# A change to a kernel

A Trainium2 kernel in Tile. Each change is traced through the code before it is run; then its result is given, and at the end why.

## The inputs

From the reference program:

~~~python
D_MODEL = 1024
BATCH = 1
SEQ = 1024
DEPTH = 1
HEAD_DIM = 64
N_HEADS = D_MODEL // HEAD_DIM
N_FOX_HEADS = N_HEADS // 2
N_SB_HEADS = N_HEADS - N_FOX_HEADS
FOX_WIDTH = N_FOX_HEADS * HEAD_DIM
SB_WIDTH = N_SB_HEADS * HEAD_DIM
MIX_WIDTH = FOX_WIDTH + SB_WIDTH
IN_COLS = 3 * FOX_WIDTH + N_FOX_HEADS + 3 * SB_WIDTH
D_FF = ((8 * D_MODEL // 3 + 127) // 128) * 128
CONV_WIDTH = 3
BLOCK_Q = 128
EPS = 1e-6
kernel_name = "hybrid_fox_stickbreaking_convffn"
_drawn_inputs = setup_inputs
def setup_inputs(seed: int = 0) -> dict:
    key = jax.random.key(seed)
    ks = jax.random.split(key, 13)
    f32 = jnp.float32
    x = jax.random.normal(ks[0], (BATCH, SEQ, D_MODEL), f32)
    attn_norm_g = 1.0 + 0.05 * jax.random.normal(ks[1], (DEPTH, D_MODEL), f32)
    w_in = jax.random.normal(ks[2], (DEPTH, D_MODEL, IN_COLS), f32) * D_MODEL ** -0.5
    forget_bias = (jnp.linspace(1.0, 6.0, N_FOX_HEADS, dtype=f32)[None, :]
                   + 0.1 * jax.random.normal(ks[3], (DEPTH, N_FOX_HEADS), f32))
    fox_out_g = 1.0 + 0.05 * jax.random.normal(ks[4], (DEPTH, FOX_WIDTH), f32)
    sb_out_g = 1.0 + 0.05 * jax.random.normal(ks[5], (DEPTH, SB_WIDTH), f32)
    w_out = jax.random.normal(ks[6], (DEPTH, MIX_WIDTH, D_MODEL), f32) * MIX_WIDTH ** -0.5
    ffn_norm_g = 1.0 + 0.05 * jax.random.normal(ks[7], (DEPTH, D_MODEL), f32)
    w_up = jax.random.normal(ks[8], (DEPTH, D_MODEL, 2 * D_FF), f32) * D_MODEL ** -0.5
    conv_w = jax.random.normal(ks[9], (DEPTH, CONV_WIDTH, 2 * D_FF), f32) * CONV_WIDTH ** -0.5
    conv_b = 0.02 * jax.random.normal(ks[10], (DEPTH, 2 * D_FF), f32)
    w_down = jax.random.normal(ks[11], (DEPTH, D_FF, D_MODEL), f32) * D_FF ** -0.5
    final_norm_g = 1.0 + 0.05 * jax.random.normal(ks[12], (D_MODEL,), f32)
    return {"x": x, "attn_norm_g": attn_norm_g, "w_in": w_in, "forget_bias": forget_bias,
            "fox_out_g": fox_out_g, "sb_out_g": sb_out_g, "w_out": w_out,
            "ffn_norm_g": ffn_norm_g, "w_up": w_up, "conv_w": conv_w, "conv_b": conv_b,
            "w_down": w_down, "final_norm_g": final_norm_g}
def setup_inputs(seed=0):
    import zlib
    import numpy as np
    out = dict(_drawn_inputs(seed))
    spreads = {}
    factors = {'conv_b': 5.135}
    for name, (base, spread) in spreads.items():
        noise = np.random.default_rng([zlib.crc32(name.encode()), seed]).standard_normal(out[name].shape)
        drawn = base * np.exp(spread * noise) if base else spread * noise
        out[name] = __import__('jax').numpy.asarray(drawn.astype(out[name].dtype))
    for name, factor in factors.items():
        out[name] = (out[name] * factor).astype(out[name].dtype)
    return out
~~~

## The kernel

This version passes the check below. Parts that the changes do not touch are left out, as marked.

~~~python
from contextlib import ExitStack
from functools import partial
import concourse.bass as bass
import concourse.tile as tile
from concourse import mybir
from concourse.masks import make_identity
from concourse._compat import with_exitstack
F32 = mybir.dt.float32
F32R = mybir.dt.float32r
BF16 = mybir.dt.bfloat16
AF = mybir.ActivationFunctionType
ALU = mybir.AluOpType
PSUM = bass.MemoryType.PSUM
DRAM = bass.MemoryType.DRAM
P = 128
D = 1024
T = 1024
KT = D // P
TB = T // P
NPAIR = 8
NFOX = 4
DFF = 2816
NJ = DFF // P
NPRE = 3
KN = (4, 3, 3)
NCH = len(KN)
PLAIN = 2 * sum(KN)
EPS = 1e-6
NEG = -1.0e30
SCALE = 0.125
CHUNKS = {
# ... lines 32 to 40 left out
C_GA, C_GO, C_GF, C_GL, C_CB, C_CW = 0, 8, 16, 24, 32, 32 + 2 * NJ
NCOL = 32 + 8 * NJ
PORD = ("a11", "s2", "a22", "a12", "s1", "s3", "s4")
PORD_D = ("a11", "a22", "s1", "s2", "a12", "s4", "s3")
ONTO = {"s2": "a11", "s4": "s1", "s3": "a11"}
LO_UP = ("s3", "s1")
LO_FIRST = ("a11", "a22", "a12")
ORDER, ORDER_LAST = (0, 1, 3, 2), (0, 1, 3, 2)
LAG, LEAD, RATE, PAUSE, TRC = 3, 40.0, 1.327, 12.0, 0.67
UA = 3
PARTS = ((0, 512), (512, 256), (768, 256))
NORM_AT = ((1, 3), (2, 3), (3, 0))
ROWS_AT = ((1, 6), (2, 6), (3, 1))
FINISH_AT = ((3, 0), (3, 1), (3, 3))
POOL_ROWS = (1, 3, 5, 7)
def f32(ap):
    return ap.bitcast(F32)
@with_exitstack
def layer(ctx, tc, xT, wqk, wv0, wv, wout, wup, wdn, cols, fbias, yT):
    nc = tc.nc
    act = nc.scalar.activation
    ctx.enter_context(tc.manual_schedule(engines={mybir.EngineType.SP}))
    const = ctx.enter_context(tc.tile_pool(name="const", bufs=1))
    dram = ctx.enter_context(tc.tile_pool(name="dram", bufs=1, space=DRAM))
    wraw = ctx.enter_context(tc.tile_pool(name="wraw", bufs=2, side="right"))
    wspl = ctx.enter_context(tc.tile_pool(name="wspl", bufs=3, side="right"))
    ident = const.tile([P, P], F32, name="ident")
    identb = const.tile([P, P], BF16, name="identb")
    ones = const.tile([P, 1], F32, name="ones")
    mask_f = const.tile([P, P], BF16, name="mask_f")
    mask_s = const.tile([P, P], BF16, name="mask_s")
    def constants():
        make_identity(nc, ident)
        nc.vector.tensor_copy(identb, ident)
        nc.vector.memset(ones, 1.0)
        maskw = stg.tile([P, P], F32, name="maskw", tag="full")
        nc.gpsimd.memset(maskw, 0.0)
        nc.gpsimd.affine_select(maskw, maskw, pattern=[[-1, P]], compare_op=ALU.is_ge,
                                fill=NEG, base=0, channel_multiplier=1)
        nc.vector.tensor_copy(mask_f, maskw)
        nc.gpsimd.affine_select(maskw, maskw, pattern=[[-1, P]], compare_op=ALU.is_ge,
                                fill=NEG, base=-1, channel_multiplier=1)
        nc.vector.tensor_copy(mask_s, maskw)
    warm = const.tile([P, 1], F32, name="warm")
    nc.vector.memset(warm, 0.0)
    act(warm, warm, AF.Square)
    col = const.tile([P, NCOL], F32, name="col")
    nc.scalar.dma_start(col, cols)
    fb = const.tile([P, 8], F32, name="fb")
    nc.scalar.dma_start(fb, fbias.to_broadcast([P, 8]))
    rst = const.tile([P, TB], F32, name="rst")
    rg = [const.tile([P, TB], F32, name=f"rg{g}") for g in range(2)]
    ss = [const.tile([P, TB], F32, name=f"ss{g}") for g in range(2)]
    def gcol(base, k):
        return col[:, base + k:base + k + 1]
    wq = []
    class W:
        def __init__(self, src, n, pieces=4, act=False):
            self.act = act
            self.src, self.n, self.pieces, self.done = src, n, pieces, 0
            self.raw = self.hi = self.lo = None
            self.pool, self.tag, self.own = wspl, "w", False
            self.index = len(wq)
            wq.append(self)
        def dma(self, a=0, b=None):
            if self.raw is None:
                self.raw = wraw.tile([P, 1056], F32, name="wraw")
            elif a == 0:
                return
            b = b or self.n
            nc.sync.dma_start(self.raw[:, a:b], self.src[:, a:b])
        def split(self, upto):
            if self.done == 0 and upto > 0:
                self.dma()
                self.hi = self.pool.tile([P, self.n if self.own else 1056], F32R, name=self.tag + "h")
                self.lo = self.pool.tile([P, self.n if self.own else 1056], F32R, name=self.tag + "l")
            while self.done < upto:
# ... lines 118 to 124 left out
                self.done += 1
        def get(self):
            self.split(self.pieces)
            return self.hi, self.lo
        def ahead(self, frac):
            for d in (1, 2):
                if self.index + d < len(wq):
                    n = wq[self.index + d]
                    n.dma()
                    if d == 1:
                        n.split(min(n.pieces, int(frac * n.pieces + 0.01)))
    def mm3(ps, ah, al, bh, bl, start, stop, more=False):
        nc.tensor.matmul(ps, ah, bh, start=start, stop=False, skip_group_check=more)
        nc.tensor.matmul(ps, ah, bl, start=False, stop=False, skip_group_check=more)
        nc.tensor.matmul(ps, al, bh, start=False, stop=stop, skip_group_check=more)
    small = ctx.enter_context(tc.tile_pool(name="small", bufs=4))
    def rsqrt_mean(out, ssum, n, width):
        v = small.tile([P, TB], F32, name="rs_v")[:, :n]
        s = small.tile([P, TB], F32, name="rs_s")[:, :n]
        nc.vector.tensor_scalar(v, ssum, 1.0 / width, EPS, ALU.mult, ALU.add)
        act(s, v, AF.Sqrt)
        nc.vector.reciprocal(s, s)
        t = small.tile([P, TB], F32, name="rs_t")[:, :n]
        nc.vector.tensor_tensor(t, s, s, ALU.mult)
        nc.vector.tensor_tensor(t, t, v, ALU.mult)
        nc.vector.tensor_scalar(t, t, -0.5, 1.5, ALU.mult, ALU.add)
        nc.vector.tensor_tensor(out, s, t, ALU.mult)
    def col_sums(ps, sq, ntb):
        for tb in range(ntb):
            nc.tensor.matmul(ps[:, tb:tb + 1], sq[:, tb * P:(tb + 1) * P], ones,
                             start=True, stop=True)
    def spread(ps, r, tb0, n):
        for j in range(n):
            nc.tensor.transpose(ps[:, j * P:(j + 1) * P],
                                r[:, tb0 + j:tb0 + j + 1].to_broadcast([P, P]), ident)
    def flat(ap):
        return ap.rearrange("p k c -> p (k c)")
    w_qk, w_v, w_o, w_up = {}, {}, {}, {}
    for p in range(NPAIR):
        if p and p % 2 == 0:
            for kh in range(2):
                w_v[p + kh] = W(flat(wv[p // 2 - 1, kh]), 1024)
# ... lines 167 to 178 left out
    ps_p = ctx.enter_context(tc.tile_pool(name="ps_p", bufs=2, space=PSUM))
    qkd = [dram.tile([2, P, T], F32, name=f"qkd{u}") for u in range(2 * NPAIR)]
    vd = [dram.tile([2, T, 2, P], F32, name=f"vd{j}") for j in range(NPAIR // 2)]
    od = [dram.tile([P, T], F32, name=f"od{p}") for p in range(NPAIR)]
    nfd = dram.tile([8, T], F32, name="nfd")
    x2d = [[dram.tile([P, 512], F32, name=f"x2d{m}_{c}") for c in range(2)] for m in range(KT)]
    x2f = [[dram.tile([P, 512], F32, name=f"x2f{m}_{c}") for c in range(2)] for m in range(KT)]
    td = [[dram.tile([P, 512], F32, name=f"td{p}_{i}") for i in range(7)] for p in range(NJ // 2)]
    xpool = ExitStack()
    xgp = xpool.enter_context(tc.tile_pool(name="xgp", bufs=1, side="right"))
    xh = [xgp.tile([P, T], F32R, name=f"xh{k}") for k in range(KT)]
    xl = [xgp.tile([P, T], F32R, name=f"xl{k}") for k in range(KT)]
    attn = ExitStack()
    stg = ctx.enter_context(tc.tile_pool(name="stg", bufs=2))
    rbc = const.tile([P, T], F32, name="rbc")
    qks = ExitStack()
    vsp = qks.enter_context(tc.tile_pool(name="vsp", bufs=3))
    def evac_qk(u, c, ps, pool=None):
        pool = pool or stg
        full = pool.tile([P, 512], F32, name="full")
        nc.vector.scalar_tensor_tensor(full, ps, SCALE if u % 2 == 0 else 1.0,
                                       rbc[:, c * 512:(c + 1) * 512], op0=ALU.mult, op1=ALU.mult)
        hl = pool.tile([P, 2, 512], F32R, name="hl")
        nc.scalar.copy(hl[:, 0, :], full)
        eng = nc.gpsimd if pool is stg else nc.vector
        eng.tensor_tensor(hl[:, 1, :], full, f32(hl[:, 0, :]), ALU.subtract)
        nc.sync.dma_start(qkd[u][:, :, c * 512:(c + 1) * 512].rearrange("h p t -> p h t"), f32(hl))
    def wslice(t, k, n=P):
        return t[:, k * n:(k + 1) * n]
    def qk_unit(u):
        w = w_qk[u]
        box = {}
        def step(c, k):
            if k == 0:
                box[c] = ps_p.tile([P, 512], F32, name="pj")
            wh, wl = w.get()
            sl = slice(c * 512, (c + 1) * 512)
            mm3(box[c], wslice(wh, k), wslice(wl, k), xh[k][:, sl], xl[k][:, sl],
                k == 0, k == KT - 1)
            w.ahead((c * KT + k + 1) / (2 * KT))
            if k == KT - 1:
                evac_qk(u, c, box[c])
# ... lines 221 to 223 left out
    yf = const.tile([P, TB, 8], F32, name="yf")
    def v_quarter(j):
        n = 264 if j == 0 else 256
        box = {}
        def step(tb, k0):
            if k0 == 0:
                box[tb] = ps_p.tile([P, 512], F32, name="pj")
            ps = box[tb]
            sl = slice(tb * P, (tb + 1) * P)
            for k in range(k0, k0 + 2):
                wh, wl = w_v[2 * j + k // 4].get()
                h = wslice(wh, k % 4, n)
                l = wslice(wl, k % 4, n)
                nc.tensor.matmul(ps[:, :n], xh[k][:, sl], h, start=(k == 0), stop=False)
                nc.tensor.matmul(ps[:, :n], xh[k][:, sl], l, start=False, stop=False)
                nc.tensor.matmul(ps[:, :n], xl[k][:, sl], h, start=False, stop=(k == KT - 1))
            if tb > 0:
                w_v[2 * j + 1].ahead((tb * KT + k0 + 2 - KT) / (TB * KT - KT))
            if k0 < KT - 2:
                return
            vs = vsp.tile([P, 2, 4, 64], F32R, name="vs")
# ... lines 245 to 258 left out
    def forget_gate():
        def t(name):
            return small.tile([P, TB * 8], F32, name=name, bufs=1)
# ... lines 262 to 274 left out
    def forget_scan(pool, nm):
        l = fgt["l"]
        nf = stg.tile([8, T], F32, name="nf", tag="hl")
        for c2 in range(2):
            ps = pool.tile([P, 512], F32, name=nm)
# ... lines 280 to 282 left out
            lt = stg.tile([8, 512], F32, name="lt", tag="full")
# ... lines 284 to 287 left out
    with tc.tile_pool(name="ps_0", bufs=6, space=PSUM) as ps0, \
            tc.tile_pool(name="st0", bufs=4) as st0:
        sqa = st0.tile([P, T], F32, name="sqa", bufs=1)
        psq = {}
        xr = []
        for k in range(KT):
            xr.append(st0.tile([P, T], F32, name=f"xr{k}", bufs=1))
# ... lines 295 to 303 left out
        for k in range(KT):
# ... lines 305 to 312 left out
            else:
                sq = st0.tile([P, T], F32, name="sq", bufs=2)
# ... lines 315 to 319 left out
        for k in range(KT):
            if k == KT - 1:
                pss = ps0.tile([P, 512], F32, name="p0")
                col_sums(pss, sqa, TB)
                rsqrt_mean(rst, pss[:, :TB], TB, D)
            for u in range(2):
                wh, wl = w_qk[u].get()
                for c in range(2):
                    if k == 0:
                        psq[u, c] = ps0.tile([P, 512], F32, name="p0")
# ... lines 330 to 334 left out
        for c in range(2):
            pb = ps0.tile([P, 512], F32, name="p0")
# ... lines 337 to 341 left out
    fp = qks.enter_context(tc.tile_pool(name="fp", bufs=2))
    qkp = qks.enter_context(tc.tile_pool(name="qkp", bufs=2))
    vp = qks.enter_context(tc.tile_pool(name="vp", bufs=2))
    bcp = attn.enter_context(tc.tile_pool(name="bcp", bufs=1))
    ptp = attn.enter_context(tc.tile_pool(name="ptp", bufs=2))
    pp = attn.enter_context(tc.tile_pool(name="pp", bufs=4))
    op = attn.enter_context(tc.tile_pool(name="op", bufs=1))
    ps_s = attn.enter_context(tc.tile_pool(name="ps_s", bufs=3, space=PSUM))
    ps_t = attn.enter_context(tc.tile_pool(name="ps_t", bufs=2, space=PSUM))
    ps_o = attn.enter_context(tc.tile_pool(name="ps_o", bufs=1, space=PSUM))
    NQ = 2
    oacc = bcp.tile([P, T], F32, name="oacc")
    qi = []
    ptl = [[bcp.tile([P, 512], F32R, name=f"pt{n}{i}") for n in "hl"] for i in range(2)]
# ... lines 356 to 362 left out
    def defer(n, f):
        pend.append([n, f])
    def tick():
        run = []
        for e in pend:
            e[0] -= 1
            if e[0] < 0:
                run.append(e)
        for e in run:
            pend.remove(e)
            e[1]()
    def load_head(p, hb):
        while fill["ready"] < p:
            step_fill()
        h0 = hb * 64
        q = qkp.tile([P, T], F32R, name="q")
        kh = qkp.tile([P, T], F32R, name="kh")
        kl = qkp.tile([P, T], F32R, name="kl")
        nc.sync.dma_start(f32(q), qkd[2 * p][:, h0:h0 + 64, :])
        for s, t in enumerate((kh, kl)):
            for r in (0, 64):
                nc.sync.dma_start(f32(t[r:r + 64]), qkd[2 * p + 1][s, h0:h0 + 64, :])
        heads[p, hb] = [q, kh, kl, None, None]
    def load_v(p, hb):
        vt = vp.tile([P, TB, P], F32R, name="vt")
        nc.sync.dma_start(f32(vt), vd[p // 2][p % 2, :, hb, :].rearrange("(b t) c -> t b c", t=P))
        heads[p, hb][3] = vt
        if p < NFOX:
            fbt = fp.tile([P, T + 1], F32, name="fbt")[:, :T]
            hd = 2 * p + hb
            nc.sync.dma_start(fbt, nfd[hd:hd + 1, :].to_broadcast([P, T]))
            heads[p, hb][4] = fbt
        if hb == 0:
            heads["o", p] = op.tile([P, T], F32, name="ot")
    def score(p, hb, i, ws):
# ... lines 398 to 400 left out
        w = pp.tile([P, T], F32, name="w")
        ws[i] = w
        m = None
        if not fox:
            if len(qi) < NQ:
                qi.append(fp.tile([P, T + 1], F32, name="fbt"))
# ... lines 407 to 409 left out
        for c0, cn in CHUNKS[i]:
            s = ps_s.tile([P, 512], F32, name="s")
            qb = q[:, i * P:(i + 1) * P]
            diag = c0 <= i * P < c0 + cn
            nc.tensor.matmul(s[:, :cn], qb, kh[:, c0:c0 + cn], start=True, stop=False)
            nc.tensor.matmul(s[:, :cn], qb, kl[:, c0:c0 + cn], start=False, stop=not diag)
            if diag:
                o = i * P - c0
                nc.tensor.matmul(s[:, o:o + P], identb, mask_f if fox else mask_s,
                                 start=False, stop=True)
            un = min(cn, n - c0)
            if fox:
                m2 = small.tile([P, 1], F32, name="m")
                nc.vector.tensor_tensor_reduce(
                    out=w[:, c0:c0 + un], in0=s[:, :un], in1=fbt[:, c0:c0 + un], scale=-1.0,
                    scalar=3.0e38 if m is None else m, op0=ALU.add, op1=ALU.min, accum_out=m2)
                m = m2
            else:
                act(qt[:, T - n + c0:T - n + c0 + un], s[:, :un], AF.Sigmoid, scale=-1.0)
                act(w[:, c0:c0 + un], s[:, :un], AF.Sigmoid)
        if fox:
            l = small.tile([P, 1], F32, name="l")
            act(w[:, :n], w[:, :n], AF.Exp, scale=-1.0, bias=m, accum_out=l)
            def rest():
                nc.vector.reciprocal(l, l)
                nc.gpsimd.tensor_scalar(w[:, :n], w[:, :n], l, 1.0, ALU.mult, ALU.mult)
        else:
            def rest():
                rev = slice(T - 1, T - n - 1 if n < T else None, -1)
                nc.vector.tensor_tensor_scan(qt[:, rev], qt[:, rev], qt[:, rev], 1.0, ALU.mult, ALU.bypass)
                nc.gpsimd.tensor_tensor(w[:, :n], w[:, :n], qt[:, T - n + 1:T + 1], ALU.mult)
        defer(0, rest)
    def trans(g, mm, ws, box):
        last = mm == g
        z = P if last else 0
        tp = ps_t.tile([P, 512], F32, name="tp")
        for a, kb in enumerate((2 * mm + 1, 2 * mm)):
            for b in range(2):
                if kb > 2 * g + b:
                    continue
                nc.tensor.transpose(tp[:, a * 256 + b * P:a * 256 + (b + 1) * P],
                                    ws[2 * g + b][:, kb * P:(kb + 1) * P], ident)
        if last:
            ph, pl = ptl[count[1] % 2]
            count[1] += 1
        else:
            ph = ptp.tile([P, 512], F32R, name="ph")
            pl = ptp.tile([P, 512], F32R, name="pl")
# ... lines 458 to 460 left out
    def pv(p, hb, g, mm, box):
        vt = heads[p, hb][3]
        if mm == 0:
            box["o"] = ps_o.tile([P, 256], F32, name="o")
        o = box["o"]
        ph, pl = box[mm]
        for a, kb in enumerate((2 * mm + 1, 2 * mm)):
            sl = slice(a * 256, (a + 1) * 256)
            nc.tensor.matmul(o, vt[:, kb, :], ph[:, sl], start=(mm == 0 and a == 0), stop=False)
            nc.tensor.matmul(o, vt[:, kb, :], pl[:, sl], start=False, stop=(mm == g and a == 1))
        if mm == g:
            h0 = hb * 64
            r, r2 = slice(h0, h0 + 64), slice(64 - h0, 128 - h0)
            ot = heads["o", p]
            def fold():
                tm = op.tile([P, 256], F32, name="tm")
                nc.vector.tensor_copy(tm[r], o[r2])
                nc.vector.tensor_tensor(ot[r, g * 256:(g + 1) * 256], o[r], tm[r], ALU.add)
            defer(0, fold)
    def finish(p):
        ot = heads["o", p]
        g = 0 if p < NFOX else 1
        def go():
# ... lines 484 to 490 left out
            sq = pp.tile([P, T], F32, name="osq", tag="w")
# ... lines 492 to 495 left out
            if p == NFOX - 1:
                defer(12, partial(sums, oacc, ps_p, "pj"))
            elif p == NPAIR - 1:
                fill["sums"] = partial(sums, oacc)
        def sums(sq, pool, nm):
            pss = pool.tile([P, 512], F32, name=nm)
            col_sums(pss, sq, TB)
            rsqrt_mean(rg[g], pss[:, :TB], TB, D // 2)
        defer(0, go)
    def attention_stream():
        hs = [(p, hb) for p in range(NPAIR) for hb in range(2)]
        prev = []
        yield 0, partial(load_v, 0, 0)
        for n, (p, hb) in enumerate(hs):
            ws = {}
            order = ORDER_LAST if n == len(hs) - 1 else ORDER
            for gi, g in enumerate(order):
                if gi == 1 and n + 1 < len(hs):
                    yield 0, partial(load_head, *hs[n + 1])
                    yield 0, partial(load_v, *hs[n + 1])
# ... lines 516 to 523 left out
                for mm in range(g + 1):
                    prev.append(pvs[mm])
                    prev += tr[mm + LAG:mm + LAG + 1]
                if n == len(hs) - 1:
                    if gi == 1:
                        prev += [(0, partial(load_og, 4)), (0, partial(load_og, 5))]
# ... lines 530 to 536 left out
    def group_spread(g, dst, pool, nm):
        for c in range(2):
            pb = pool.tile([P, 512], F32, name=nm)
            spread(pb, rg[g], 4 * c, 4)
            nc.scalar.copy(dst[:, c * 512:(c + 1) * 512], pb)
    def load_og(p, last=False):
        if p == NPAIR - 1:
            raw = heads["o", p]
        else:
            raw = stg.tile([P, T], F32, name="oraw", tag="hl")
            nc.sync.dma_start(raw, od[p])
        pool = fill["ogp"] if p < NFOX else fill["ogs"]
        hi = pool.tile([P, T], F32R, name=f"ogh{p}")
        lo = pool.tile([P, T], F32R, name=f"ogl{p}")
        act(hi, raw, AF.Copy, scale=gcol(C_GO, p))
        nc.vector.scalar_tensor_tensor(lo, raw, gcol(C_GO, p), f32(hi), op0=ALU.mult, op1=ALU.subtract)
        fill["og"][p] = (hi, lo)
    def open_out():
        xpool.close()
        fill["ogs"] = osx.enter_context(tc.tile_pool(name="ogs", bufs=1, side="right"))
        fill["ogp"] = ogf.enter_context(tc.tile_pool(name="ogp", bufs=1, side="right"))
        group_spread(0, rbc, ps_p, "pj")
        fill["og"] = {}
        for p in range(4):
            load_og(p)
    def out_step(part, m, c, k, ps):
        og = fill["og"]
        sl = slice(c * 512, (c + 1) * 512)
        w = w_o[part, m // 2]
        wh, wl = w.get()
        kk = (m % 2) * 4 + k
        oh, ol = og[k if part == 0 else 4 + k]
        mm3(ps, wslice(wh, kk), wslice(wl, kk), oh[:, sl], ol[:, sl], k == 0, k == 3)
        return w, sl
    def fox_out():
        box = {}
        def step(m, c, k):
            if c == 0 and k == 0:
                box["x"] = stg.tile([P, T], F32, name="xin", tag="hl")
                nc.sync.dma_start(box["x"], xT[m * P:(m + 1) * P, :])
            if k == 0:
                box["p"] = ps_p.tile([P, 512], F32, name="pj")
            w, sl = out_step(0, m, c, k, box["p"])
            w.ahead(((m % 2) * 8 + c * 4 + k + 1) / 16)
            if k == 3:
                t = stg.tile([P, 512], F32, name="t1", tag="full")
# ... lines 583 to 589 left out
    def fill_stream():
        yield from v_quarter(0)
        yield 0, forget_gate
        for p in range(1, NPAIR):
# ... lines 594 to 596 left out
            if p == 1:
                yield 0, partial(forget_scan, ps_p, "pj")
            yield from qk_unit(2 * p + 1)
            yield 0, partial(fill.__setitem__, "ready", p)
        yield 0, open_out
        yield PAUSE, lambda: None
        yield from fox_out()
    fs = fill_stream()
    tf = ta = 0.0
    def step_fill():
        nonlocal tf
        nxt = next(fs, None)
        if nxt is None:
            return False
        tf += nxt[0]
        nxt[1]()
        return True
    def fill_to(t):
        while tf < t and step_fill():
            pass
    fill_to(10.0)
# ... lines 618 to 627 left out
    for m in range(2):
        box[m] = ps_p.tile([P, 512], F32, name="pj")
    for k in range(4):
        out_step(1, 0, 0, k, box[0])
    w_o[1, 0].ahead(0.5)
    fill["sums"](ps_t, "tp")
    for k in range(4):
        out_step(1, 1, 0, k, box[1])
    w_o[1, 0].ahead(1.0)
    group_spread(1, rbc, ps_s, "s")
    attn.close()
    qks.close()
    ogf.close()
    x2x = ExitStack()
    b1p = ctx.enter_context(tc.tile_pool(name="b1p", bufs=1))
    sp_ = ctx.enter_context(tc.tile_pool(name="sp_", bufs=1))
    x2p = x2x.enter_context(tc.tile_pool(name="x2p", bufs=1))
    ps_u = ctx.enter_context(tc.tile_pool(name="ps_u", bufs=6, space=PSUM))
    def halves(pool, name):
        return [[pool.tile([P, 512], F32R, name=f"{name}{n}{k}") for n in "hl"] for k in range(4)]
    b11, b21 = halves(b1p, "b11"), halves(b1p, "b21")
    x2 = {}
    def load_x2(m, c):
        x2[m, c] = x2p.tile([P, 512], F32, name=f"x2_{m}_{c}")
        nc.sync.dma_start(x2[m, c], x2d[m][c])
    for m in range(4):
        load_x2(m, 0)
    turn = [0]
    def bank():
        turn[0] += 1
        if (turn[0] - 1) % 8 < 6:
            return ps_u.tile([P, 512], F32, name="u")
        return ps_p.tile([P, 512], F32, name="pj")
    def norm_cols(sqs, n):
        pn = bank()
        for tb in range(n):
            for i, sq in enumerate(sqs):
                nc.tensor.matmul(pn[:, tb:tb + 1], sq[:, tb * P:(tb + 1) * P], ones,
                                 start=(i == 0), stop=(i == len(sqs) - 1))
        rr = small.tile([P, TB], F32, name="rr")
        rsqrt_mean(rr[:, :n], pn[:, :n], n, D)
        return rr
    def norm_rows(rr, n, dst):
        pb = bank()
        spread(pb, rr, 0, n)
        nc.scalar.copy(dst, pb[:, :n * P])
    def split(dst, src, eng=None):
        nc.scalar.copy(dst[0], src)
        (eng or nc.vector).tensor_tensor(dst[1], src, f32(dst[0]), ALU.subtract)
    def normed(k, c):
        t = x2[k, c]
        nc.vector.scalar_tensor_tensor(t, t, gcol(C_GF, k), rbc[:, c * 512:(c + 1) * 512],
                                       op0=ALU.mult, op1=ALU.mult)
        return t
    sqs = {}
    for c in range(2):
        sl = slice(c * 512, (c + 1) * 512)
        for m in range(KT):
            if (m, c) not in x2:
                load_x2(m, c)
            if c == 0:
                if m + 4 < KT and (m + 4, 0) not in x2:
                    load_x2(m + 4, 0)
                if m >= 4:
                    for q in (2 * m - 8, 2 * m - 7):
                        load_x2(q, 1)
            if c == 0 and m < 2:
                ps = box[m]
            else:
                ps = bank()
                for k in range(4):
                    w, _ = out_step(1 + c, m, c, k, ps)
                    w.ahead(((m % 2) * 4 + k + 1) / 8)
            t = stg.tile([P, 512], F32, name="t1", tag="full")
# ... lines 702 to 704 left out
            if m == 0:
                if c == 1:
                    rr = norm_cols(sqs[0], 4)
                sqa = x2p.tile([P, 512], F32, name="sqa")
                act(sqa, x2[m, c], AF.Square)
            else:
                sq = stg.tile([P, 512], F32, name="sq", tag="hl")
                act(sq, x2[m, c], AF.Square)
                if m < KT - 1:
                    nc.gpsimd.tensor_tensor(sqa, sqa, sq, ALU.add)
                else:
                    sqs[c] = (sqa, sq)
            if c == 1:
                if m == 1:
                    norm_rows(rr, 4, rbc[:, :512])
                elif m > 1:
                    for k in (m - 2,) if m < 6 else (2 * m - 8, 2 * m - 7):
                        f = normed(k, 0)
                        split(b11[k] if k < 4 else b21[k - 4], f)
    osx.close()
    tp_ = ctx.enter_context(tc.tile_pool(name="tblk", bufs=1, side="right"))
    t2, t4, t1, t3, b22 = (halves(tp_, n) for n in ("t2", "t4", "t1", "t3", "b22"))
    def product(w, o, b, n=4, onto=None):
        ps = onto or bank()
        wh, wl = w
        for k in range(n):
            sl = slice(o + k * P, o + (k + 1) * P)
            mm3(ps, wh[:, sl], wl[:, sl], b[k][0], b[k][1], k == 0 and onto is None, k == n - 1,
                onto is not None)
        return ps
    steps = [("u", j, 4) for j in range(NJ)] + [(c, mp, KN[c]) for c in range(NCH) for mp in range(KT // 2)]
    NS = len(steps)
    st = [dict() for _ in steps]
    def first(j):
        w = w_up[j]
        st[j]["m1"] = product(w.get(), 0, b11)
        w.ahead(0.5)
    def second(j):
        w = w_up[j]
        st[j]["m2"] = product(w.get(), 512, b21)
        w.ahead(1.0)
    first(0)
    rr = norm_cols(sqs[1], 4)
    for q in (3, 7):
        act(x2[q, 1], x2[q, 1], AF.Copy, scale=gcol(C_GF, q))
    norm_rows(rr, 4, rbc[:, 512:])
    first(1)
    first(2)
    stream = [(j, n) for j in range(NS) for n in (PORD if j < NJ else PORD_D)
              if j >= NPRE or n not in ("a11", "a12")]
    made, tiles, plain = {}, {}, {}
    pos = [0]
    def weights(j, half):
        c, i, kn = steps[j]
        if c == "u":
            return flat(wup[2 * i + half])
        o = (sum(KN[:c]) * KT + (2 * i + half) * kn) * 2 * P * P
        return wdn[o:o + 2 * kn * P * P].rearrange("(p c) -> p c", p=P)
    def raws(j):
        if j < NS and "g" not in st[j]:
            for n, half in (("v", 1), ("g", 0)):
                t = wraw.tile([P, 1056], F32, name="wraw")[:, :2 * P * steps[j][2]]
                st[j][n] = t
                nc.sync.dma_start(t, weights(j, half))
        if j == NS:
            for q in range(2):
                plain[q] = wraw.tile([P, 1056], F32, name="wraw")
                o = (PLAIN * KT + 8 * q) * P * P
                nc.sync.dma_start(plain[q][:, :1024],
                                  wdn[o:o + 8 * P * P].rearrange("(p c) -> p c", p=P))
    def sums(j):
        d = st[j]
        w = steps[j][2] * P
        g, v = d["g"], d["v"]
        for n in ("s1", "s2", "s3"):
            d[n] = sp_.tile([P, 512], F32, name=n)[:, :w]
        d["s4"] = d["s2"]
        nc.gpsimd.tensor_tensor(d["s1"], v[:, :w], v[:, w:], ALU.add)
        nc.gpsimd.tensor_tensor(d["s2"], d["s1"], g[:, :w], ALU.subtract)
    def sums2(j):
        d = st[j]
        w = steps[j][2] * P
        g, v = d["g"], d["v"]
        nc.gpsimd.tensor_tensor(d["s3"], g[:, :w], v[:, :w], ALU.subtract)
        nc.gpsimd.tensor_tensor(d["s4"], g[:, w:], d["s2"], ALU.subtract)
    def pair_tile():
        return wspl.tile([P, 1056], F32R, name="wh"), wspl.tile([P, 1056], F32R, name="wl")
    def produce(i):
        j, n = stream[i]
        if i % 2 == 0:
            tiles[i // 2] = pair_tile()
        h, l = tiles[i // 2]
        w = steps[j][2] * P
        o = (i % 2) * 512
        raws(j)
        d = st[j]
        if n[0] == "s" and "s1" not in d:
            sums(j)
        src = {"a11": lambda: d["g"][:, :w], "a12": lambda: d["g"][:, w:],
               "a22": lambda: d["v"][:, w:]}.get(n, lambda: d[n])()
        nc.scalar.copy(h[:, o:o + w], src)
        eng = nc.vector if j > NJ or n in (LO_UP if j < NJ else LO_FIRST) else nc.gpsimd
        eng.tensor_tensor(l[:, o:o + w], src, f32(h[:, o:o + w]), ALU.subtract)
        made[j, n] = ((h, l), o)
        if n == "s2":
            sums2(j)
        if n == ("a12" if j >= NPRE else "a22"):
            raws(j + 1)
    def plain_split(q):
        h, l = pair_tile()
        for o in (0, 512):
            sl = slice(o, o + 512)
            nc.scalar.copy(h[:, sl], plain[q][:, sl])
            (nc.vector if o else nc.gpsimd).tensor_tensor(l[:, sl], plain[q][:, sl], f32(h[:, sl]), ALU.subtract)
        plain[q] = (h, l)
    def ahead_to(i):
        while pos[0] < min(i + 1, len(stream)):
            produce(pos[0])
            pos[0] += 1
    hold, m1, ua = {}, {}, {}
    second(0)
    second(1)
    second(2)
    for j in range(2):
        hold[j] = stg.tile([P, T], F32, name="hold", tag="hl")
        nc.scalar.copy(hold[j][:, :512], st[j]["m1"])
    def hi(dst, src):
        nc.scalar.copy(dst[0], src)
    def lo(dst, src):
        nc.vector.tensor_tensor(dst[1], src, f32(dst[0]), ALU.subtract)
    def c11(j):
        nc.vector.tensor_tensor(hold[j][:, 512:], st[j]["m2"], hold[j][:, :512], ALU.add)
    x4 = {}
    for k in range(4):
# ... lines 839 to 847 left out
        if k == 2:
            x4[k] = x2p.tile([P, 512], F32, name="sqa")
        else:
            x4[k] = stg.tile([P, 512], F32, name="t2f", tag="full")
# ... lines 852 to 880 left out
    upp = up.enter_context(tc.tile_pool(name="upp", bufs=1))
    for j in range(NPRE):
        m1[j] = upp.tile([P, 512], F32, name="m1s", bufs=UA)
        ua[j] = upp.tile([P, T], F32, name="ua", bufs=UA)
# ... lines 885 to 890 left out
    def conv(t, u, us):
        cw = C_CW + 3 * u
        act(t, us, AF.Identity, scale=col[:, cw + 2:cw + 3], bias=gcol(C_CB, u))
        for s, tap in ((1, 1), (2, 0)):
            nc.vector.scalar_tensor_tensor(t[:, s:], us[:, :T - s], col[:, cw + tap:cw + tap + 1],
                                           t[:, s:], op0=ALU.mult, op1=ALU.add)
    idx = 0
    bmat = {"a11": b11, "s2": t2, "a22": t4, "s1": t1, "s3": t3, "a12": b21, "s4": b22}
    kind = {n: i for i, n in enumerate(PORD)}
    tt = nc.vector.tensor_tensor
    buf = {"n": 0}
    def stage(upphase):
        i = buf["n"] % 6
        buf["n"] += 1
        if upphase:
            if i in (0, 1):
                if i == 0:
                    buf["ua"] = upp.tile([P, T], F32, name="ua", bufs=UA)
                return buf["ua"][:, i * 512:(i + 1) * 512]
            if i in (3, 5):
                return upp.tile([P, 512], F32, name="m1s", bufs=UA)
        elif i % 3:
            if i % 3 == 1:
                buf["hl"] = stg.tile([P, T], F32, name="hl", tag="hl")
            return buf["hl"][:, (i % 3 - 1) * 512:(i % 3) * 512]
        return stg.tile([P, 512], F32, name="ffr", tag="full")
    def operand(dst, src, upphase, eng=None):
        raw = stage(upphase)
        nc.sync.dma_start(raw, src)
        split(dst, raw, eng)
    def operands(n, c, upphase):
        for i in range(KN[c]):
            operand(bmat[n][i], td[sum(KN[:c]) + i][kind[n]], upphase,
                    nc.gpsimd if i == 0 else None)
    def save(p, n, t):
        nc.sync.dma_start(td[p][kind[n]], t)
    def combine(p, fe, fo):
        b11_, b12_, b21_, b22_ = fe[:, :512], fe[:, 512:], fo[:, :512], fo[:, 512:]
        save(p, "a11", b11_)
        save(p, "a12", b21_)
        save(p, "s4", b22_)
        x1 = stg.tile([P, 512], F32, name="x1", tag="full")
        tt(x1, b12_, b11_, ALU.subtract)
        save(p, "s1", x1)
        x2_ = stg.tile([P, 512], F32, name="x2", tag="full")
# ... lines 936 to 939 left out
        x4 = stg.tile([P, 512], F32, name="x4", tag="full")
        tt(x4, x2_, b21_, ALU.subtract)
        save(p, "a22", x4)
    prev = None
    for j in range(NJ):
        d = st[j]
        for n in PORD:
            if j < NPRE and n in ("a11", "a12"):
                continue
            ahead_to(idx + 4)
            w, o = made[j, n]
            idx += 1
            ps = product(w, o, bmat[n])
            if n == "a11":
                m1[j] = upp.tile([P, 512], F32, name="m1s", bufs=UA)
                nc.scalar.copy(m1[j], ps)
            elif n == "s2":
                u2 = upp.tile([P, 512], F32, name="u2")
                tt(u2, ps, m1[j], ALU.add)
            elif n == "a22":
                m4 = ps
            elif n == "s1":
                u4 = upp.tile([P, 512], F32, name="u4")
                tt(u4, ps, u2, ALU.add)
                m5 = ps
            elif n == "s3":
                u3 = upp.tile([P, 512], F32, name="u3")
                ub = upp.tile([P, T], F32, name="ub")
# ... lines 968 to 970 left out
            elif n == "a12":
                ua[j] = upp.tile([P, T], F32, name="ua", bufs=UA)
                tt(ua[j][:, :512], ps, m1[j], ALU.add)
            elif n == "s4":
                tt(ua[j][:, 512:], ps, u4, ALU.add)
            if j == NJ - 1:
                operands(n, 0, True)
        tv = upp.tile([P, T], F32, name="tv")
        conv(tv, 2 * j + 1, ub)
        tg = stg.tile([P, T], F32, name="tg", tag="hl")
# ... lines 981 to 983 left out
        if j % 2 == 0:
            prev = tg
        elif j < PLAIN:
            combine(j // 2, prev, tg)
        if j >= PLAIN and j < NJ - 1:
            for c in range(2):
                nc.sync.dma_start(td[j // 2][2 * (j % 2) + c], tg[:, c * 512:(c + 1) * 512])
    up.close()
    buf["n"] = 0
    fin = ctx.enter_context(tc.tile_pool(name="fin", bufs=1))
    y = {}
    for m in range(KT):
        for c in range(2):
            y[m, c] = fin.tile([P, 512], F32, name=f"y{m}_{c}")
    def load_y(mp):
        for m in (2 * mp, 2 * mp + 1):
            for c in range(2):
                nc.sync.dma_start(y[m, c], x2f[m][c])
        if mp == 1:
            for c in range(2):
                nc.sync.dma_start(td[-1][2 + c], tg[:, c * 512:(c + 1) * 512])
    spare = [t[n] for n in range(KN[1], 4) for t in (b11, t2, t4, b21, t1, t3)]
    rest = {}
    for s in range(NJ, NS):
        c, mp, kn = steps[s]
        ev, od_ = 2 * mp, 2 * mp + 1
        on = {}
        for n in PORD_D:
            ahead_to(idx + 4)
            if s == NS - 1 and n == PORD_D[3]:
                plain_split(0)
            if s == NS - 1 and n == PORD_D[-1]:
                plain_split(1)
            w, o = made[s, n]
            idx += 1
            ps = on[n] = product(w, o, bmat[n], kn, on.get(ONTO.get(n)))
            if c == 0 and n == PORD_D[0]:
                if mp == 0:
                    load_y(0)
                elif mp < KT // 2 - 1:
                    load_y(mp + 1)
            if c == 0 and mp == 0 and n == PORD_D[3]:
                load_y(1)
            if n in ("a11", "a12"):
                tt(y[ev, 0], ps, y[ev, 0], ALU.add)
            elif n == "a22":
                tt(y[od_, 0], y[od_, 0], ps, ALU.subtract)
            elif n in ("s2", "s4"):
                tt(y[ev, 1], ps, y[ev, 1], ALU.add)
            else:
                tt(y[od_, 1], ps, y[od_, 1], ALU.add)
                if n == "s3":
                    tt(y[od_, 0], ps, y[od_, 0], ALU.add)
            if mp == KT // 2 - 1 and c < NCH - 1:
                operands(n, c + 1, False)
            if c == 1 and mp == 1 and kind[n] < 4:
                i = kind[n]
                rest[i // 2, i % 2] = spare[i]
                operand(spare[i], td[-1][i], False)
    sqp, rrs = {}, {}
    def norm_part(i):
        rrs[i] = norm_cols(sqp[i], PARTS[i][1] // P)
    def rows_part(i):
        norm_rows(rrs[i], PARTS[i][1] // P, rbc[:, PARTS[i][0]:sum(PARTS[i])])
    def finish_part(i):
        t0, tn = PARTS[i]
        rb = rbc[:, t0:t0 + tn]
        h, o = t0 // 512, t0 % 512
        for m in range(KT):
            t = y[m, h][:, o:o + tn]
            if m in POOL_ROWS:
                nc.gpsimd.tensor_tensor(t, t, rb, ALU.mult)
            else:
                nc.vector.scalar_tensor_tensor(t, t, gcol(C_GL, m), rb, op0=ALU.mult, op1=ALU.mult)
            eng = nc.scalar if i == len(PARTS) - 1 and m % 2 == 0 else nc.sync
            eng.dma_start(yT[m * P:(m + 1) * P, t0:t0 + tn], t)
    def events(i, m):
        for places, f in ((NORM_AT, norm_part), (ROWS_AT, rows_part), (FINISH_AT, finish_part)):
            for q, at in enumerate(places):
                if at == (i, m):
                    f(q)
    for i, (t0, tn) in enumerate(PARTS):
        h, o = t0 // 512, t0 % 512
        sqa = sp_.tile([P, 512], F32, name=f"s{i % 2 + 1}")[:, :tn]
        for m in range(KT):
            events(i, m)
            ps = bank()[:, :tn]
            wh, wl = plain[m // 4]
            for r in range(2):
# ... lines 1073 to 1077 left out
            sq = stg.tile([P, T], F32, name="sq", tag="hl")[:, :tn]
# ... lines 1079 to 1084 left out
    for m in range(4):
        events(len(PARTS), m)
_INS = ["xT", "wqk", "wv0", "wv", "wout", "wup", "wdn", "cols", "fbias"]
_OUTS = [((D, T), "float32")]
def _layout(x, attn_norm_g, w_in, forget_bias, fox_out_g, sb_out_g, w_out,
            ffn_norm_g, w_up, conv_w, conv_b, w_down, final_norm_g):
    import numpy as np
    w_in, w_out, w_up, w_down = (np.asarray(a)[0] for a in (w_in, w_out, w_up, w_down))
    sb = 3 * 512 + 8
    def unit(w, c0, n=P, k0=0, kn=KT):
        return w[k0 * P:(k0 + kn) * P, c0:c0 + n].reshape(kn, P, n).transpose(1, 0, 2)
    wqk = []
    for p in range(NPAIR):
        b = p * P if p < NFOX else sb + (p - NFOX) * P
        wqk += [unit(w_in, b), unit(w_in, b + 512)]
    vc = [1024, 1280, sb + 1024, sb + 1280]
    wf = np.concatenate([w_in[:, 1024:1280], w_in[:, 1536:1544]], axis=1)
    wv0 = np.stack([unit(wf, 0, 264, 4 * kh, 4) for kh in range(2)])
    wv = np.stack([np.stack([unit(w_in, vc[j], 256, 4 * kh, 4) for kh in range(2)]) for j in (1, 2, 3)])
    wo = w_out.reshape(2, 4, P, 4, 2, P).transpose(0, 3, 2, 4, 1, 5).reshape(2, 4, P, 1024)
    wup = []
    for j in range(NJ):
        wup += [unit(w_up, j * P), unit(w_up, DFF + j * P)]
    wd = w_down.reshape(NJ, P, KT, P)
    wdn, k0 = [], 0
    for kn in KN:
        q = wd[k0:k0 + 2 * kn].reshape(kn, 2, P, KT, P).transpose(3, 2, 1, 0, 4)
        wdn.append(q.reshape(-1))
        k0 += 2 * kn
    wdn.append(wd[PLAIN:].reshape(2, P, 2, 4, P).transpose(2, 1, 3, 0, 4).reshape(-1))
    def cols(v):
        return np.asarray(v).reshape(-1, P).T
    def gv(v):
        return np.asarray(v).reshape(2, NJ, P).transpose(2, 1, 0)
    cw = np.stack([gv(conv_w[0][t]) for t in range(3)], axis=-1)
    c = np.concatenate([cols(attn_norm_g[0]), cols(fox_out_g[0]), cols(sb_out_g[0]),
                        cols(ffn_norm_g[0]), cols(final_norm_g),
                        gv(conv_b[0]).reshape(P, -1), cw.reshape(P, -1)], axis=1)
    return {"xT": np.asarray(x)[0].T, "wqk": np.stack(wqk), "wv0": wv0, "wv": wv, "wout": wo,
            "wup": np.stack(wup), "wdn": np.concatenate(wdn), "cols": c,
            "fbias": np.asarray(forget_bias)}
def kernel(**inputs):
    import numpy as _np
    import concourse.bacc as _bacc
    import concourse.tile as _tile
    from concourse import mybir as _mybir
    from concourse.bass_utils import run_bass_kernel_spmd as _run
    laid = _layout(**{k: _np.asarray(v) for k, v in inputs.items()})
    nc = _bacc.Bacc("TRN2", target_bir_lowering=False, num_devices=1)
    arrays, args = {}, []
    for name in _INS:
        a = _np.ascontiguousarray(laid[name])
        arrays[f"in_{name}_dram"] = a
        args.append(nc.dram_tensor(f"in_{name}_dram", a.shape, _mybir.dt.from_np(a.dtype), kind="ExternalInput").ap())
    for i, (shape, dtype) in enumerate(_OUTS):
        dt = _mybir.dt.from_np(_np.dtype(dtype))
        args.append(nc.dram_tensor(f"out_{i}_dram", shape, dt, kind="ExternalOutput").ap())
    with _tile.TileContext(nc) as tc:
        layer(tc, *args)
    r = _run(nc, [arrays], core_ids=[0])
    y = r.results[0]["out_0_dram"]
    return _np.ascontiguousarray(_np.asarray(y).T)[None]
~~~

## The check

Each version is built for the chip and then run in the instruction-level simulator with its race detector on. The run must end, and the outputs must be finite and agree with the reference within bounds. A version can fail by a data race, a semaphore race, a deadlock, NaN or inf, wrong values, a read of memory that it has not written, or a refusal by the build. The simulator fills memory that was never written with NaN and refuses most reads of bytes that still belong to an earlier tile. Tile gives a tile its slot at its first write; tiles of one tag take their slots in the order in which the code first writes them, while other ready work may be reordered; a deadlock over slots is found when the kernel is built. The race detector takes semaphore waits and drains, with what follows from them, as order. Queue order serves between TensorE's matmuls and transposes, except in the row-tile case below; on another engine it does not order a compute instruction's write after an earlier compute instruction's read, whatever the distance. It also counts as data races, when nothing orders them, two engines on one PSUM bank and 32-partition quadrant, reads included; two matmuls from different row tiles of one tiling mode into one bank and quadrant; and two Pool instructions in which different Q7 cores both read or both write the same 16 partitions, the cores being counted from each operand's start partition. A wait on an engine's compute instruction covers its earlier compute instructions. Most reads of SBUF or PSUM bytes last written under another tensor's name are refused, padding included.

## Change 1, to the kernel above

~~~diff
--- before.py
+++ after.py
@@ -62,7 +62,7 @@
     ctx.enter_context(tc.manual_schedule(engines={mybir.EngineType.SP}))
     const = ctx.enter_context(tc.tile_pool(name="const", bufs=1))
     dram = ctx.enter_context(tc.tile_pool(name="dram", bufs=1, space=DRAM))
-    wraw = ctx.enter_context(tc.tile_pool(name="wraw", bufs=2, side="right"))
+    wraw = ctx.enter_context(tc.tile_pool(name="wraw", bufs=4, side="right"))
     wspl = ctx.enter_context(tc.tile_pool(name="wspl", bufs=3, side="right"))
     ident = const.tile([P, P], F32, name="ident")
     identb = const.tile([P, P], BF16, name="identb")
@@ -640,7 +640,7 @@
     ogf.close()
     x2x = ExitStack()
     b1p = ctx.enter_context(tc.tile_pool(name="b1p", bufs=1))
-    sp_ = ctx.enter_context(tc.tile_pool(name="sp_", bufs=1))
+    sp_ = ctx.enter_context(tc.tile_pool(name="sp_", bufs=2))
     x2p = x2x.enter_context(tc.tile_pool(name="x2p", bufs=1))
     ps_u = ctx.enter_context(tc.tile_pool(name="ps_u", bufs=6, space=PSUM))
     def halves(pool, name):
@@ -724,8 +724,8 @@
     osx.close()
     tp_ = ctx.enter_context(tc.tile_pool(name="tblk", bufs=1, side="right"))
     t2, t4, t1, t3, b22 = (halves(tp_, n) for n in ("t2", "t4", "t1", "t3", "b22"))
-    def product(w, o, b, n=4, onto=None):
-        ps = onto or bank()
+    def product(w, o, b, n=4, onto=None, pool=None):
+        ps = onto or (pool.tile([P, 512], F32, name="u" if pool is ps_u else "pj") if pool else bank())
         wh, wl = w
         for k in range(n):
             sl = slice(o + k * P, o + (k + 1) * P)
@@ -750,8 +750,16 @@
     norm_rows(rr, 4, rbc[:, 512:])
     first(1)
     first(2)
-    stream = [(j, n) for j in range(NS) for n in (PORD if j < NJ else PORD_D)
+    units = [(j,) for j in range(NJ)] + [(j, j + 1) for j in range(NJ, NS, 2)]
+    stream = [(j, n) for q in units for n in (PORD if q[0] < NJ else PORD_D) for j in q
               if j >= NPRE or n not in ("a11", "a12")]
+    follow = {}
+    for q, r in zip(units, units[1:] + [(NS,)]):
+        if len(q) == len(r):
+            follow.update({j: (i,) for j, i in zip(q, r)})
+        else:
+            follow.update({j: () for j in q})
+            follow[q[-1]] = r
     made, tiles, plain = {}, {}, {}
     pos = [0]
     def weights(j, half):
@@ -809,7 +817,8 @@
         if n == "s2":
             sums2(j)
         if n == ("a12" if j >= NPRE else "a22"):
-            raws(j + 1)
+            for q in follow[j]:
+                raws(q)
     def plain_split(q):
         h, l = pair_tile()
         for o in (0, 512):
@@ -1004,26 +1013,22 @@
                 nc.sync.dma_start(td[-1][2 + c], tg[:, c * 512:(c + 1) * 512])
     spare = [t[n] for n in range(KN[1], 4) for t in (b11, t2, t4, b21, t1, t3)]
     rest = {}
-    for s in range(NJ, NS):
-        c, mp, kn = steps[s]
-        ev, od_ = 2 * mp, 2 * mp + 1
+    for unit in units[NJ:]:
+        c, _, kn = steps[unit[0]]
+        last = steps[unit[-1]][1] == KT // 2 - 1
         on = {}
-        for n in PORD_D:
+        for at, (n, s) in enumerate((n, s) for n in PORD_D for s in unit):
+            mp = steps[s][1]
+            ev, od_ = 2 * mp, 2 * mp + 1
             ahead_to(idx + 4)
-            if s == NS - 1 and n == PORD_D[3]:
-                plain_split(0)
-            if s == NS - 1 and n == PORD_D[-1]:
-                plain_split(1)
+            if s >= NS - 2 and at in (10, 12):
+                plain_split(at // 2 - 5)
             w, o = made[s, n]
             idx += 1
-            ps = on[n] = product(w, o, bmat[n], kn, on.get(ONTO.get(n)))
-            if c == 0 and n == PORD_D[0]:
-                if mp == 0:
-                    load_y(0)
-                elif mp < KT // 2 - 1:
-                    load_y(mp + 1)
-            if c == 0 and mp == 0 and n == PORD_D[3]:
-                load_y(1)
+            ps = on[s, n] = product(w, o, bmat[n], kn, on.get((s, ONTO.get(n))),
+                                    pool=ps_p if n in ("a22", "a12") else ps_u)
+            if c == 0 and unit[0] == NJ and at in (0, 2, 6, 10):
+                load_y((0, 2, 6, 10).index(at))
             if n in ("a11", "a12"):
                 tt(y[ev, 0], ps, y[ev, 0], ALU.add)
             elif n == "a22":
@@ -1034,9 +1039,11 @@
                 tt(y[od_, 1], ps, y[od_, 1], ALU.add)
                 if n == "s3":
                     tt(y[od_, 0], ps, y[od_, 0], ALU.add)
-            if mp == KT // 2 - 1 and c < NCH - 1:
+            if s != unit[-1]:
+                continue
+            if last and c < NCH - 1:
                 operands(n, c + 1, False)
-            if c == 1 and mp == 1 and kind[n] < 4:
+            if c == 1 and not last and kind[n] < 4:
                 i = kind[n]
                 rest[i // 2, i % 2] = spare[i]
                 operand(spare[i], td[-1][i], False)
@@ -1130,7 +1137,8 @@
     from concourse import mybir as _mybir
     from concourse.bass_utils import run_bass_kernel_spmd as _run
     laid = _layout(**{k: _np.asarray(v) for k, v in inputs.items()})
-    nc = _bacc.Bacc("TRN2", target_bir_lowering=False, num_devices=1)
+    nc = _bacc.Bacc("TRN2", target_bir_lowering=False, num_devices=1,
+                    dynamic_dma_scratch_size=1024)
     arrays, args = {}, []
     for name in _INS:
         a = _np.ascontiguousarray(laid[name])
~~~

### Trace

1. Hunks in order.
 - `wraw` goes from 2 to 4 bufs of [P,1056] F32 (right side).
 - `sp_` goes from 1 to 2 bufs (tags s1, s2, s3, [P,512] F32).
 - `product` gains `pool`, so a caller can choose `ps_u` (tag "u") or `ps_p` (tag "pj").
 - `stream` is built from `units`: single steps for 0..21, pairs for 22..33. `follow` maps a step to those whose raws it requests.
 - `produce` calls `raws(q)` for `follow[j]`.
 - The down loop runs over pairs, with `at` counting 0..13. It changes `plain_split`, the `on` keys, the banks, and the places of `load_y`, `operands` and `spare`.
 - `Bacc` gets `dynamic_dma_scratch_size=1024`.

2. Space. `wraw` adds 2 × 1056 × 4 = 8448 bytes per partition. `sp_` adds 3 × 2048 = 6144, and only in the late phase. Together they add 14592. The Trainium skill gives the descriptor scratch as 16 KiB per partition; 16384 − 1024 = 15360 bytes come back. The late phase grows by 768 bytes less than it gains, and the early phase by much less. The scratch serves DMAs issued from GpSimd; every printed `dma_start` is on `nc.sync` or `nc.scalar`. No space fault follows.

3. `units` and `follow`. NJ = 22 and NS = 22 + 12 = 34. Pairs are (22,23), (24,25), ..., (32,33), each inside one chunk of four steps. `follow[0]` = (1,); `follow[21]` is first () and then (22,23) through `follow[q[-1]] = r`; `follow[22]` = (24,), `follow[23]` = (25,); `follow[32]` = (), `follow[33]` = (34,). Every key exists, and `raws(34)` takes the `j == NS` branch.

4. Do the raw slots survive? At (21,"a12"), `raws(22)` takes the two slots of step 20 and `raws(23)` those of step 21. The last reads of step 21's g and v are the a12 copy and subtract, traced just before; s1, s3 and s4 come from `sp_`. At (22,"a12"), where `raws(24)` is called, the final read of 22's raw tiles has just been traced; 25 follows 23 likewise. The two `plain` tiles are requested after the final reads of step 32, whose a12 precedes that of 33. This closes.

5. `sp_` slots. `sums(22)` takes the set of step 20 and `sums(23)` that of step 21. Step 21's last entry in `stream` lies before (23,"s1"). `sums(24)` takes the set of 22, which ended with (22,"s3"). In-place `s4` over `s2` is still written after the s2 split of the same step. With two sets alive for two interleaved steps, nothing is overwritten early.

6. Split-weight pairs. `ahead_to(idx + 4)` keeps pairs idx//2 to idx//2 + 2 alive, which is 3 slots. The stream has 15 + 19·7 + 84 = 232 entries, and the last unit starts at 218. At `at` = 10, idx = 228, so all entries are produced and `plain_split(0)` takes the slot of pair 113 (entries 226 and 227), already consumed. At `at` = 12, `plain_split(1)` takes the slot of pair 114 (228 and 229), consumed. `at // 2 - 5` gives 0 and 1. `raws(34)` is issued at the production of position 9, reached at `at` = 5, before either split. This closes.

7. PSUM. New banks per unit: a11 twice and s1 twice in `ps_u`, a22 twice and a12 twice in `ps_p`. The accumulations `ONTO` (s2 and s3 onto a11, s4 onto s1) are looked up as `(s, ONTO.get(n))`, so steps do not mix; for a11 the key `(s, None)` is absent. In `ps_u`, unit 22/23 uses four of six slots. The next unit's a11 tiles take the other two and its s1 tiles take slots of 22 and 23, whose last is finished at s3. In `ps_p`, a12 of 22 takes the slot of a22 of 22, whose VectorE read is already traced. Each group has its own bank, so, as the Trainium skill says of zero regions, no `start=True` clears the bits of another open group. 2 + 6 = 8 banks is unchanged, and the names "u" and "pj" are the ones `bank()` uses.

8. `load_y`. It fills rows by step: `for m in (2 * mp, 2 * mp + 1)`, so `load_y(0)` writes y[0] and y[1] and `load_y(1)` writes y[2] and y[3]. The new call is `if c == 0 and unit[0] == NJ and at in (0, 2, 6, 10): load_y((0, 2, 6, 10).index(at))`. Are the rows of step 23 loaded before its first use? The enumeration is `(n, s) for n in PORD_D for s in unit`, n outer:
 - at 0: n = a11, s = 22, mp = 0. `load_y(0)` runs, then `tt(y[0, 0], ps, y[0, 0], ALU.add)`. Good.
 - at 1: n = a11, s = 23, mp = 1, ev = 2. No `load_y`, then `tt(y[ev, 0], ps, y[ev, 0], ALU.add)` on y[2, 0].
 - at 2: n = a22, s = 22. `load_y(1)` issues the DMA into y[2, 0].
 So the add at `at` = 1 reads y[2, 0] before its load is traced.

9. Could something else have written y[2, 0]? The tiles are made by `y[m, c] = fin.tile(...)` after `up.close()`, each with its own name in a bufs=1 pool, and the only printed writer is `load_y`, called only at this place. No left-out line lies between the creation of `y` and this loop. Tile orders the instructions by traced dependencies, so the later DMA waits for the add and cannot be moved before it. The add is itself the first write of y[2, 0] and reads the same bytes as its second input. Those bytes are either never written or last written under a tile of another pool, on every schedule.

10. Consequence beyond the read: the DMA at `at` = 2 then overwrites the sum, so the a11 product of step 23 would be lost from y[2, 0] anyway. That is second, because the bad read comes earlier.

11. Other loads. Steps 24 and 25 use y[4..7] from at 0 of the next unit, while `load_y(2)` and `load_y(3)` ran at 6 and 10 of the first. y[3, 0] is first used at at 3 (a22, s = 23), after at 2. `td[-1][2 + c]` is stored in `load_y(1)`, before `rest` reads it in unit (26,27). These close.

12. `operands` and `spare`. `if s != unit[-1]: continue` delays both until the second step's product has read `bmat[n]`. `last` is true for (24,25), (28,29) and (32,33), and chunk 2 is excluded by `c < NCH - 1`. The spare tiles, b11[3], t2[3], t4[3] and b21[3], are unused when kn = 3. This closes.

13. Weighing: slots, banks, space and accumulation hold. The fault certain on every schedule is VectorE's add into y[2, 0] at `at` = 1, one place ahead of its `load_y(1)`. The forecast is a refused read of unwritten or another tile's bytes; a NaN or wrong sum would only come after it.

Verdict before the run: it reads memory that it has not written, or goes out of bounds (chance of passing: 3 in 100).

### Result

The version read memory that it had not written, or went out of bounds.

~~~text
RuntimeError: Attempt to read data for sbuf tensor y2_0_11277 (id: 1584) accessed memory that's potentially conflicting with
  - ua_11244 (line 917, id: 1575)
~~~

## Trying a fix

Steps 8 and 9 found it: y2_0_11277 (id 1584) is y[2, 0], read by step 23's add at `at` 1, and ua_11244 (id 1575, line 917) is the closed pool's tile whose bytes it meets. The repair must call `load_y(1)` at place 1.

~~~diff
--- before.py
+++ after.py
@@ -1028,6 +1028,6 @@
             ps = on[s, n] = product(w, o, bmat[n], kn, on.get((s, ONTO.get(n))),
                                     pool=ps_p if n in ("a22", "a12") else ps_u)
-            if c == 0 and unit[0] == NJ and at in (0, 2, 6, 10):
-                load_y((0, 2, 6, 10).index(at))
+            if c == 0 and unit[0] == NJ and at in (0, 1, 6, 10):
+                load_y((0, 1, 6, 10).index(at))
             if n in ("a11", "a12"):
                 tt(y[ev, 0], ps, y[ev, 0], ALU.add)
~~~

At place 1 the load of y[2] and y[3] is traced before the add, so the add waits for it and no later load overwrites the sum. The store of `tg` on the SP queue also moves earlier; it waits only for work already traced, so no cycle arises. Slots and space do not change. The remaining risk is a second fault in the paired order that the refused read hid. Chance of passing: 88 in 100.

The patched version passed the check.

The run confirms that tracing `load_y(1)` before the add at place 1 cures the refused read; it says nothing of a chip, where the patched version was not run. No order beyond the needed load is added, and the pairing stays. The four y loads and the `tg` stores merely enter the SP queue one product earlier. "The repair must call `load_y(1)` at place 1" is false: place 0, beside `load_y(0)`, also stands ahead of the add.

## Why change 1 failed

The deciding rule, from the stated check, is that most reads of bytes last written under another tensor's name are refused, and this add's read is one of them. Before the change step 23 began after all seven products of step 22, and `load_y(1)` stood at `n == PORD_D[3]` of step 22. That order protected the add.

A chip would be harmed as well (not run): the add would use old bytes, and the later load, kept after it by Tile's dependencies, would overwrite the sum and lose step 23's a11 product.

The trace in hindsight. The forecast was right. Step 8 decided it by unrolling `at` 0, 1 and 2 with `mp` and `ev`; step 9 left open whether the bytes were unwritten or another tile's, and the message settles that.

One wording in step 9 is false: "the only printed writer is `load_y`". The five `tt` calls in the down loop write y tiles too; none touches y[2, 0] before `at` 1, so the finding stands.

Step 4 names the a12 copy and subtract as the last reads of both g and v. They read g alone; v is last read earlier, by the a22 split, so the slots are still free in time.

The counts recompute: 14592 against 15360 bytes, 232 stream entries, last unit from 218. The lost product of step 10 is absent from the patched version, since its load precedes the add. Its pass also supports, in the simulator only, the closings on slots, banks and space in steps 2 to 7, 11 and 12.

To carry over. When a loop is interleaved over pairs of steps, list for each position which step's tile is read and updated, and check that each tile's load stands before that tile's first use, in the second step as well as in the first.
